# GLA score computation regrouped: decay moved partly onto packed query blocks, fewer and wider score matmuls, new score layout

A Trainium2 kernel in Tile, reviewed for correctness before it was run.

## The reference

~~~python
import jax, jax.numpy as jnp
from jax import lax
import numpy as np
D_MODEL = 2048
BATCH = 1
SEQ = 256
DEPTH = 2
CHUNK = 64
N_MIXERS = 2
EPS = 1e-6
GLA_HEADS = 4
GLA_DK = D_MODEL // 2
GLA_DV = D_MODEL
GLA_DK_HEAD = GLA_DK // GLA_HEADS
GLA_DV_HEAD = GLA_DV // GLA_HEADS
GLA_GATE_RANK = 16
GLA_TAU = 16.0
GLA_IN = 2 * GLA_DK + 2 * GLA_DV + GLA_GATE_RANK
SGU_WIDTH = D_MODEL
SGU_BLOCK = 128
SGU_GROUPS = 8
SGU_GROUP_DIM = SGU_WIDTH // SGU_GROUPS
SGU_IN = 3 * SGU_WIDTH
N_GLA_LAYERS = (DEPTH + 1) // 2
N_SGU_LAYERS = DEPTH // 2
kernel_name = "hybrid_gla_sgu_sandwich_trunk"
def rmsnorm(x, gain):
    xf = x.astype(jnp.float32)
    y = xf * lax.rsqrt(jnp.mean(xf * xf, axis=-1, keepdims=True) + EPS)
    return (y * gain.astype(jnp.float32)).astype(x.dtype)
def gla_mixer(h, w_in, w_gate2, b_gate, o_gain, w_out):
    B, S, _ = h.shape
    nc = S // CHUNK
    proj = h @ w_in
    q, k, v, g, glr = jnp.split(
        proj, [GLA_DK, 2 * GLA_DK, 2 * GLA_DK + GLA_DV, 2 * GLA_DK + 2 * GLA_DV], axis=-1)
    log_a = jax.nn.log_sigmoid((glr @ w_gate2 + b_gate).astype(jnp.float32)) / GLA_TAU
    def to_chunks(t, dh):
        return t.astype(jnp.float32).reshape(B, nc, CHUNK, GLA_HEADS, dh).transpose(1, 0, 3, 2, 4)
    qc = to_chunks(q, GLA_DK_HEAD) * (GLA_DK_HEAD ** -0.5)
    kc = to_chunks(k, GLA_DK_HEAD)
    vc = to_chunks(v, GLA_DV_HEAD)
    la = to_chunks(log_a, GLA_DK_HEAD)
    bcum = jnp.cumsum(la, axis=3)
    b_end = bcum[:, :, :, -1:, :]
    k_dec = kc * jnp.exp(b_end - bcum)
    decay = jnp.exp(b_end[:, :, :, 0, :])
    def step(state, xs):
        q_i, k_i, v_i, d_i = xs
        state = state * d_i[..., None] + jnp.einsum('bhck,bhcv->bhkv', k_i, v_i)
        return state, jnp.einsum('bhck,bhkv->bhcv', q_i, state)
    s0 = jnp.zeros((B, GLA_HEADS, GLA_DK_HEAD, GLA_DV_HEAD), jnp.float32)
    _, o = lax.scan(step, s0, (qc, k_dec, vc, decay))
    o = o.transpose(1, 0, 3, 2, 4).reshape(B, S, GLA_HEADS, GLA_DV_HEAD)
    o = o * lax.rsqrt(jnp.mean(o * o, axis=-1, keepdims=True) + EPS)
    o = o.reshape(B, S, GLA_DV) * o_gain.astype(jnp.float32)
    o = o.astype(h.dtype) * jax.nn.silu(g)
    return o @ w_out
def sgu_mixer(h, w_in, ln_gain, ln_bias, w_spatial, b_spatial, w_out):
    B, S, _ = h.shape
    nb = S // SGU_BLOCK
    proj = h @ w_in
    u, v, g = jnp.split(proj, 3, axis=-1)
    u = jax.nn.gelu(u)
    vf = jax.nn.gelu(v).astype(jnp.float32)
    mu = jnp.mean(vf, axis=-1, keepdims=True)
    var = jnp.mean(jnp.square(vf - mu), axis=-1, keepdims=True)
    vn = (vf - mu) * lax.rsqrt(var + EPS) * ln_gain.astype(jnp.float32) + ln_bias.astype(jnp.float32)
    vn = vn.reshape(B, nb, SGU_BLOCK, SGU_GROUPS, SGU_GROUP_DIM)
    pos_chunk = jnp.arange(SGU_BLOCK) // CHUNK
    mask = pos_chunk[:, None] >= pos_chunk[None, :]
    ws = jnp.where(mask[None], w_spatial, 0).astype(jnp.float32)
    vs = jnp.einsum('gij,bnjgd->bnigd', ws, vn) \
        + b_spatial.astype(jnp.float32).T[None, None, :, :, None]
    vs = vs.reshape(B, S, SGU_WIDTH).astype(h.dtype)
    return (u * vs * jax.nn.silu(g)) @ w_out
def setup_inputs(seed: int = 0) -> dict:
    key = jax.random.key(seed)
    ks = jax.random.split(key, 15)
    f32 = jnp.float32
    nrm = lambda k, shape, scale: jax.random.normal(k, shape, f32) * scale
    return {
        "x": nrm(ks[0], (BATCH, SEQ, D_MODEL), 1.0),
        "norm_pre": 1.0 + nrm(ks[1], (DEPTH, D_MODEL), 0.02),
        "norm_post": 1.0 + nrm(ks[2], (DEPTH, D_MODEL), 0.02),
        "gla_w_in": nrm(ks[3], (N_GLA_LAYERS, D_MODEL, GLA_IN), D_MODEL ** -0.5),
        "gla_w_gate2": nrm(ks[4], (N_GLA_LAYERS, GLA_GATE_RANK, GLA_DK), GLA_GATE_RANK ** -0.5),
        "gla_b_gate": nrm(ks[5], (N_GLA_LAYERS, GLA_DK), 0.1),
        "gla_o_gain": 1.0 + nrm(ks[6], (N_GLA_LAYERS, GLA_DV), 0.02),
        "gla_w_out": nrm(ks[7], (N_GLA_LAYERS, GLA_DV, D_MODEL), GLA_DV ** -0.5),
        "sgu_w_in": nrm(ks[8], (N_SGU_LAYERS, D_MODEL, SGU_IN), D_MODEL ** -0.5),
        "sgu_ln_gain": 1.0 + nrm(ks[9], (N_SGU_LAYERS, SGU_WIDTH), 0.02),
        "sgu_ln_bias": nrm(ks[10], (N_SGU_LAYERS, SGU_WIDTH), 0.02),
        "sgu_w_spatial": nrm(ks[11], (N_SGU_LAYERS, SGU_GROUPS, SGU_BLOCK, SGU_BLOCK), SGU_BLOCK ** -0.5),
        "sgu_b_spatial": 1.0 + nrm(ks[12], (N_SGU_LAYERS, SGU_GROUPS, SGU_BLOCK), 0.1),
        "sgu_w_out": nrm(ks[13], (N_SGU_LAYERS, SGU_WIDTH, D_MODEL), SGU_WIDTH ** -0.5),
    }
def reference(x, norm_pre, norm_post, gla_w_in, gla_w_gate2, gla_b_gate, gla_o_gain,
              gla_w_out, sgu_w_in, sgu_ln_gain, sgu_ln_bias, sgu_w_spatial, sgu_b_spatial,
              sgu_w_out):
    for i in range(DEPTH):
        h = rmsnorm(x, norm_pre[i])
        j = i // N_MIXERS
        if i % N_MIXERS == 0:
            y = gla_mixer(h, gla_w_in[j], gla_w_gate2[j], gla_b_gate[j], gla_o_gain[j], gla_w_out[j])
        else:
            y = sgu_mixer(h, sgu_w_in[j], sgu_ln_gain[j], sgu_ln_bias[j], sgu_w_spatial[j],
                          sgu_b_spatial[j], sgu_w_out[j])
        x = x + rmsnorm(y, norm_post[i])
    return x
_drawn_inputs = setup_inputs
def setup_inputs(seed=0):
    import zlib
    import numpy as np
    out = dict(_drawn_inputs(seed))
    spreads = {}
    factors = {}
    for name, (base, spread) in spreads.items():
        noise = np.random.default_rng([zlib.crc32(name.encode()), seed]).standard_normal(out[name].shape)
        drawn = base * np.exp(spread * noise) if base else spread * noise
        out[name] = __import__('jax').numpy.asarray(drawn.astype(out[name].dtype))
    for name, factor in factors.items():
        out[name] = (out[name] * factor).astype(out[name].dtype)
    return out
~~~

## The kernel before

This version passed the check below.

~~~python
from contextlib import ExitStack
import concourse.bass as bass
import concourse.tile as tile
from concourse import mybir
from concourse.masks import make_identity
from concourse._compat import with_exitstack
F32 = mybir.dt.float32
F32R = mybir.dt.float32r
BF16 = mybir.dt.bfloat16
AF = mybir.ActivationFunctionType
ALU = mybir.AluOpType
PSUM = bass.MemoryType.PSUM
P = 128
EPS = 1e-6
CHUNK = 64
HEADS = 4
RANK = 16
TAU = 16.0
GROUPS = 8
KC = 2
LAG = 5
AHEAD = 4
WARM = 12
FILL = (0, 3, 0, 3)
SLOTS = 22
RAWS = 4
SPLITS = 7
START = (2, 4, 6)
@with_exitstack
def trunk(
    ctx: ExitStack,
    tc: tile.TileContext,
    x: bass.AP,
    norm_pre: bass.AP,
    norm_post: bass.AP,
    gla_w_in: bass.AP,
    gla_w_gate2: bass.AP,
    gla_b_gate: bass.AP,
    gla_o_gain: bass.AP,
    gla_w_out: bass.AP,
    sgu_w_in: bass.AP,
    sgu_ln_gain: bass.AP,
    sgu_ln_bias: bass.AP,
    sgu_w_spatial: bass.AP,
    sgu_b_spatial: bass.AP,
    sgu_w_out: bass.AP,
    out: bass.AP,
):
    nc = tc.nc
    D = x.shape[2]
    KT = D // P
    NT = x.shape[1] // P
    DK = D // 2
    NJ = DK // P
    JH = NJ // HEADS
    DV = D // HEADS
    GD = D // GROUPS
    xf = x[0]
    of = out[0]
    C = CHUNK
    S4 = [P, 4, NT * P]
    const = ctx.enter_context(tc.tile_pool(name="const", bufs=1))
    slots = ctx.enter_context(tc.tile_pool(name="slots", bufs=SLOTS))
    wraw = ctx.enter_context(tc.tile_pool(name="wraw", bufs=RAWS))
    wsp = ctx.enter_context(tc.tile_pool(name="wsp", bufs=SPLITS))
    gains = ctx.enter_context(tc.tile_pool(name="gains", bufs=3))
    work = ctx.enter_context(tc.tile_pool(name="work", bufs=5))
    stat = ctx.enter_context(tc.tile_pool(name="stat", bufs=1))
    acc = ctx.enter_context(tc.tile_pool(name="acc", bufs=4, space=PSUM))
    tps = ctx.enter_context(tc.tile_pool(name="tps", bufs=2, space=PSUM))
    aux = ctx.enter_context(tc.tile_pool(name="aux", bufs=2, space=PSUM))
    def small(name, n=1):
        return stat.tile([P, n], F32, name=name, tag=name)
    def slot(shape, dtype, name):
        return slots.tile(shape, dtype, name=name, tag="slot")
    def w512(name, dtype=F32):
        return work.tile([P, 512], dtype, name=name, tag="w512")
    def load(parts, c, fine):
        w = sum(n for _, _, n in parts)
        raw = wraw.tile([P, KC, w], F32, name="raw", tag="raw")
        at = 0
        for src, c0, n in parts:
            rows = src[c * KC * P : (c + 1) * KC * P, c0 : c0 + n].rearrange("(a p) n -> p a n", p=P)
            for ks in pieces(fine):
                nc.sync.dma_start(raw[:, ks, at : at + n], rows[:, ks, :])
            at += n
        return raw
    def pieces(fine):
        return [slice(k, k + 1) for k in range(KC)] if fine else [slice(0, KC)]
    def split(raw, hi, lo, eng, ks):
        nc.scalar.copy(hi[:, ks], raw[:, ks])
        eng.tensor_tensor(lo[:, ks], raw[:, ks], hi[:, ks].bitcast(F32), op=ALU.subtract)
    NS = KT // KC
    class Stream:
        def __init__(self, groups, boundaries, mid):
            self.mid = mid
            self.groups = groups
            self.steps = [(g, c) for g in range(len(groups)) for c in range(NS)]
            self.raw, self.split, self.ps, self.live = {}, {}, {}, []
            n = len(self.steps)
            self.order = []
            i = 0
            turns = {b * NS + d: LAG for b in boundaries for d in (-LAG, 0)}
            turns.update({d: 2 for d in range(0, NS, 2)})
            while i < n:
                m = turns.get(i, 1)
                self.order += [(i + d, t) for t in range(NT) for d in range(m)]
                i += m
        def load(self, i):
            if i < len(self.steps) and i not in self.raw:
                g, c = self.steps[i]
                self.raw[i] = load(self.groups[g]["parts"], c, i == 0)
        def fetch(self, i):
            if i < len(self.steps) and i not in self.split:
                self.load(i)
                self.parts(i)
                self.divide(i, nc.gpsimd if i in START else nc.vector, slice(0, KC))
        def parts(self, i):
            shape = [P, KC, self.raw[i].shape[2]]
            self.split[i] = [wsp.tile(shape, F32R, name=n, tag=n) for n in ("whi", "wlo")]
        def divide(self, i, eng, ks):
            split(self.raw[i], *self.split[i], eng, ks)
        def start(self, gen):
            if gen is not None:
                self.live.append([0, gen])
        def advance(self):
            for e in list(self.live):
                if e[0] > 0:
                    e[0] -= 1
                    continue
                try:
                    e[0] = (next(e[1]) or 1) - 1
                except StopIteration:
                    self.live.remove(e)
        def part(self, i, t):
            g, c = self.steps[i]
            grp = self.groups[g]
            w = sum(n for _, _, n in grp["parts"])
            if c == 0:
                self.ps[g, t] = acc.tile([P, 512], F32, name="acc", tag="acc")
            pt = self.ps[g, t][:, :w]
            ah, al = grp["lhs"]()
            sl = slice(t * P, (t + 1) * P)
            wh, wl = self.split[i]
            for k in range(KC):
                kt = c * KC + k
                xh, xl = ah[kt // 4][:, kt % 4, sl], al[kt // 4][:, kt % 4, sl]
                nc.tensor.matmul(pt, xh, wh[:, k, :], start=kt == 0, stop=False)
                nc.tensor.matmul(pt, xl, wh[:, k, :], start=False, stop=False)
                nc.tensor.matmul(pt, xh, wl[:, k, :], start=False, stop=kt == KT - 1)
                if k == 0 and (i, t) in self.mid:
                    self.mid[i, t]()
            if t == 0 and c == 2 and "pre" in grp:
                self.start(grp["pre"]())
            if c == NS - 1:
                self.start(grp["done"](t, pt))
        def run(self):
            freed, at = 0, 0
            for i, t in self.order:
                self.part(i, t)
                self.advance()
                if t == NT - 1:
                    freed = i + 1
                at = max(at, i)
                for j in range(at + 1, min(at + (AHEAD if at >= NS else 2), freed + SPLITS - 1) + 1):
                    self.fetch(j)
            while self.live:
                self.advance()
    def split_T(dst, t, c, tp):
        ah, al = dst
        sl = slice(t * P, (t + 1) * P)
        nc.scalar.copy(ah[c][:, :, sl], tp)
        nc.vector.tensor_tensor(al[c][:, :, sl], tp, ah[c][:, :, sl].bitcast(F32), op=ALU.subtract)
    def transpose4(src):
        tp = tps.tile([P, 4, P], F32, name="tp", tag="tp")
        for k in range(4):
            nc.tensor.transpose(tp[:, k, :], src[:, k * P : (k + 1) * P], ident)
        return tp
    def new_T(name):
        return (
            [slot(S4, F32R, f"{name}h{c}") for c in range(4)],
            [slot(S4, F32R, f"{name}l{c}") for c in range(4)],
        )
    def rstd(sumsq, n, name):
        return power(sumsq, 1.0 / n, EPS, name)
    def power(x, by, plus, name):
        ms = small(name + "_ms")
        nc.vector.tensor_scalar(ms, x, by, plus, op0=ALU.mult, op1=ALU.add)
        r = small(name)
        nc.gpsimd.tensor_tensor(r, ms, mhalf, op=ALU.pow)
        return r
    def sumsq(src, dst):
        sq = work.tile([P, 512], BF16, name="sq", tag="sq", bufs=2)
        nc.scalar.activation(sq[:, : src.shape[1]], src, AF.Square, accum_out=dst)
    def row_rstd(src, name):
        ss = small(name + "_ss", 4)
        for c in range(4):
            sumsq(src[:, c * 512 : (c + 1) * 512], ss[:, c : c + 1])
        s1 = small(name + "_s1")
        nc.vector.reduce_sum(s1, ss, axis=mybir.AxisListType.X)
        return rstd(s1, D, name)
    def bcast(vecs, cs):
        g = gains.tile([P, 2, 512], F32, name="gb", tag="gb")
        for i, (v, c) in enumerate(zip(vecs, cs)):
            nc.sync.dma_start(
                g[:, i, :], v[c * 512 : (c + 1) * 512].unsqueeze(0).to_broadcast([P, 512])
            )
        return g
    xs = [const.tile([P, D], F32, name=f"x{t}", tag=f"x{t}") for t in range(NT)]
    vec = const.tile([16, P], F32, name="vec")
    nc.scalar.dma_start(vec, norm_pre[0].rearrange("(a p) -> a p", p=P))
    def load_x(t, c, c0=0, n=512):
        cs = slice(c * 512 + c0, c * 512 + c0 + n)
        nc.sync.dma_start(xs[t][:, cs], xf[t * P : (t + 1) * P, cs])
    ident = const.tile([P, P], F32, name="ident")
    make_identity(nc, ident)
    mhalf = const.tile([P, 1], F32, name="mhalf")
    nc.gpsimd.memset(mhalf, -0.5)
    U = const.tile([P, P + 2], F32, name="U")
    nc.gpsimd.memset(U, 0.0)
    for c in range(2):
        r = slice(c * C, (c + 1) * C)
        nc.gpsimd.memset(U[r, r], 1.0 / TAU)
        nc.gpsimd.affine_select(
            out=U[r, r], in_=U[r, r], pattern=[[-1, C]], compare_op=ALU.is_gt,
            fill=0.0, base=0, channel_multiplier=1,
        )
        nc.gpsimd.memset(U[r, P + c : P + c + 1], 1.0 / TAU)
    gpre0 = const.tile([P, KT], F32, name="gpre0")
    bsp = const.tile([P, GROUPS], F32, name="bsp")
    hT = new_T("hT")
    def make_hT(t, c):
        tp = transpose4(xs[t][:, c * 512 : (c + 1) * 512])
        tmp = w512("ttmp").rearrange("p (a b) -> p a b", b=P)
        gain = gpre0[:, c * 4 : c * 4 + 4].unsqueeze(2).to_broadcast([P, 4, P])
        nc.vector.tensor_tensor(tmp, tp, gain, op=ALU.mult)
        split_T(hT, t, c, tmp)
    def make_first(k0, tp):
        (ah, *_), (al, *_) = hT
        for k in (k0, k0 + 1):
            nc.scalar.activation(ah[:, k, 0:P], tp[:, k - k0, :], AF.Copy, scale=gpre0[:, k : k + 1])
        for k in (k0, k0 + 1):
            nc.vector.scalar_tensor_tensor(
                al[:, k, 0:P], tp[:, k - k0, :], gpre0[:, k : k + 1], ah[:, k, 0:P].bitcast(F32),
                op0=ALU.mult, op1=ALU.subtract,
            )
    W = gla_w_in[0]
    q0, k0, v0, g0, l0 = 0, DK, 2 * DK, 2 * DK + D, 2 * DK + 2 * D
    groups = []
    q, k, la, ek, kd, k2, qT = ([None] * 2 for _ in range(7))
    st = {}
    r0 = [None] * NT
    def q_done(i):
        def f(t, ps):
            if t == 0:
                q[i] = slot([P, NT, 512], F32, f"q{i}")
            if i == 0:
                r0[t] = row_rstd(xs[t], f"r0{t}")
            nc.vector.tensor_scalar(
                q[i][:, t, :], ps, r0[t], float((DK // HEADS) ** -0.5), op0=ALU.mult, op1=ALU.mult
            )
        return f
    for i in range(2):
        groups.append(dict(parts=[(W, q0 + i * 512, 512)], lhs=lambda: hT, done=q_done(i)))
    wg = [None]
    def pre_gate():
        wgr = slot([P, DK], F32, "wgr")
        nc.gpsimd.memset(wgr, 0.0)
        for b in range(4):
            nc.sync.dma_start(wgr[b * 32 : b * 32 + RANK], gla_w_gate2[0])
            nc.sync.dma_start(wgr[b * 32 + RANK : b * 32 + RANK + 1], gla_b_gate)
        wg[0] = slot([P, DK], F32R, "wg")
        yield 8
        nc.scalar.copy(wg[0], wgr)
        for b in (1, 3):
            bs = slice(b * 32, b * 32 + 32)
            nc.vector.tensor_tensor(wg[0][bs], wgr[bs], wg[0][bs].bitcast(F32), op=ALU.subtract)
    groups[1]["pre"] = pre_gate
    G = [const.tile([P, 4, 32], F32, name=f"G{t}", tag=f"G{t}") for t in range(NT)]
    GT = const.tile([P, NT * P], F32R, name="GT")
    for t in range(NT):
        nc.gpsimd.memset(G[t], 0.0)
        nc.gpsimd.memset(G[t][:, 0:2, RANK : RANK + 1], 1.0)
    eS = small("eS", NJ * 4).rearrange("p (j c) -> p j c", c=4)
    dE = small("dE", NJ * 4).rearrange("p (j c) -> p j c", c=4)
    dX = small("dX", NJ * 2).rearrange("p (j c) -> p j c", c=2)
    def gates():
        for t in range(NT):
            gp = aux.tile([P, 512], F32, name="gp", tag="aux")
            nc.tensor.transpose(gp[:, 0:P], G[t].rearrange("p b n -> p (b n)"), ident)
            nc.vector.tensor_copy(GT[:, t * P : (t + 1) * P], gp[:, 0:P])
        for c in range(2):
            la[c] = slot([P, NT, 512], F32, f"la{c}")
            ek[c] = slot(S4, F32, f"ek{c}")
        yield 3
        za = {}
        for t in range(NT):
            for c in range(2):
                zp = aux.tile([P, 512], F32, name="zp", tag="aux")
                nc.tensor.matmul(
                    zp, GT[:, t * P : (t + 1) * P], wg[0][:, c * 512 : (c + 1) * 512], start=True, stop=True
                )
                za[t, c] = w512("za")
                nc.scalar.activation(za[t, c], zp, AF.Abs)
                nc.vector.tensor_scalar(la[c][:, t, :], zp, 0.0, None, op0=ALU.min)
                yield 1
        for a in za.values():
            nc.scalar.activation(a, a, AF.Exp, scale=-1.0)
            yield 1
        for (t, c), a in za.items():
            nc.scalar.activation(a, a, AF.Ln, bias=1.0)
            nc.vector.tensor_tensor(la[c][:, t, :], la[c][:, t, :], a, op=ALU.subtract)
            yield 1
        one = small("one")
        nc.scalar.activation(one, mhalf, AF.Exp)
        yield 3
        for t in range(NT):
            for j0 in range(0, NJ, 2):
                sp = aux.tile([P, 2, P + 2], F32, name="sp", tag="aux")
                for i in range(2):
                    j = j0 + i
                    nc.tensor.matmul(
                        sp[:, i, :], la[j // 4][:, t, (j % 4) * P : (j % 4 + 1) * P], U,
                        start=True, stop=True,
                    )
                jl = j0 % 4
                nc.scalar.activation(
                    ek[j0 // 4][:, jl : jl + 2, t * P : (t + 1) * P], sp[:, :, 0:P], AF.Exp
                )
                nc.vector.tensor_copy(eS[:, j0 : j0 + 2, 2 * t : 2 * t + 2], sp[:, :, P : P + 2])
                yield 1
        nc.scalar.activation(dE, eS, AF.Exp)
        dS = small("dS", NJ)
        nc.vector.tensor_tensor(dS, eS[:, :, 2], eS[:, :, 3], op=ALU.add)
        nc.vector.tensor_copy(dX[:, :, 0], dE[:, :, 2])
        nc.scalar.activation(dX[:, :, 1], dS, AF.Exp)
    A = [None] * 2
    def keys(t):
        a, b = slice(t * P, t * P + C), slice(t * P + C, (t + 1) * P)
        tt = slice(t * P, (t + 1) * P)
        for c in range(2):
            js = slice(c * 4, c * 4 + 4)
            if t == 0:
                kd[c] = slot(S4, F32, f"kd{c}")
                k2[c] = slot(S4, F32, f"k2{c}")
                qT[c] = slot(S4, F32, f"qT{c}")
                A[c] = [slot([P, 2, 3 * P], F32R, f"A{c}{x}") for x in range(2)]
                for x in range(2):
                    nc.gpsimd.memset(A[c][x].bitcast(F32), 0.0)
            kp = transpose4(k[c][:, t, :])
            nc.vector.tensor_tensor(kd[c][:, :, tt], kp, ek[c][:, :, tt], op=ALU.mult)
            nc.gpsimd.tensor_copy(k2[c][:, :, b], kd[c][:, :, b])
            nc.vector.tensor_tensor(
                k2[c][:, :, a], kd[c][:, :, a],
                dE[:, js, 2 * t + 1 : 2 * t + 2].to_broadcast([P, 4, C]), op=ALU.mult,
            )
            yield 1
            qp = transpose4(q[c][:, t, :])
            nc.scalar.copy(qT[c][:, :, tt], qp)
            yield 1
            if t == 1:
                if c == 0:
                    st["qx"] = slot([P, NJ, P], F32, "qx")
                for e in range(2):
                    es = slice(e * C, (e + 1) * C)
                    nc.vector.tensor_tensor(
                        st["qx"][:, js, es], qT[c][:, :, P + e * C : P + (e + 1) * C],
                        dX[:, js, e : e + 1].to_broadcast([P, 4, C]), op=ALU.mult,
                    )
        if t == 1:
            yield 2
            yield from scores()
    def scores():
        for h in range(HEADS):
            sc = aux.tile([P, 512], F32, name="sc", tag="aux")
            for t in range(NT):
                o = t * P
                for jl in range(JH):
                    j = h * JH + jl
                    c, i = j // 4, j % 4
                    nc.tensor.matmul(
                        sc[0:C, o : o + C], kd[c][:, i, o : o + C], qT[c][:, i, o : o + C],
                        start=jl == 0, stop=jl == JH - 1,
                    )
                for jl in range(JH):
                    j = h * JH + jl
                    c, i = j // 4, j % 4
                    nc.tensor.matmul(
                        sc[:, o + C : o + P], k2[c][:, i, o : o + P], qT[c][:, i, o + C : o + P],
                        start=jl == 0, stop=jl == JH - 1,
                    )
            for jl in range(JH):
                j = h * JH + jl
                nc.tensor.matmul(
                    sc[:, 2 * P : 3 * P], k2[j // 4][:, j % 4, 0:P], st["qx"][:, j, :],
                    start=jl == 0, stop=jl == JH - 1,
                )
            ah, al = (A[h // 2][x][:, h % 2, :] for x in range(2))
            def views(a):
                v = a[:, 0 : 2 * P].rearrange("p (t s) -> p t s", s=P)
                return v[0:C, :, 0:C], v[:, :, C:P], a[:, 2 * P : 3 * P]
            for d, l, s in zip(views(ah), views(al), views(sc)):
                nc.scalar.copy(d, s)
                nc.vector.tensor_tensor(l, s, d.bitcast(F32), op=ALU.subtract)
            yield 1
    kcols = [(0, 336), (336, 344), (680, 344)]
    def k_done(i):
        c0, n = kcols[i]
        def f(t, ps):
            if t == 0 and i == 0:
                k[0] = slot([P, NT, 512], F32, "k0")
            if t == 0 and i == 1:
                k[1] = slot([P, NT, 512], F32, "k1")
            if i == 0:
                gf = small(f"gf{t}", RANK)
                nc.vector.tensor_scalar(gf, ps[:, n:], r0[t], None, op0=ALU.mult)
                ghr = stat.tile([P, RANK], F32R, name=f"ghr{t}", tag=f"ghr{t}")
                nc.vector.tensor_copy(ghr, gf)
                for b in (0, 1):
                    nc.vector.tensor_copy(G[t][:, b, 0:RANK], ghr.bitcast(F32))
                for b in (2, 3):
                    nc.vector.tensor_tensor(G[t][:, b, 0:RANK], gf, ghr.bitcast(F32), op=ALU.subtract)
            for c in range(2):
                a, b = max(c0, c * 512), min(c0 + n, (c + 1) * 512)
                if a < b:
                    nc.vector.tensor_scalar(
                        k[c][:, t, a - c * 512 : b - c * 512], ps[:, a - c0 : b - c0], r0[t], None, op0=ALU.mult
                    )
            yield 3
            if i == 0 and t == 1:
                yield from gates()
            if i == 2:
                yield from keys(t)
        return f
    for i, (c0, n) in enumerate(kcols):
        parts = [(W, k0 + c0, n)] + ([(W, l0, RANK)] if i == 0 else [])
        groups.append(dict(parts=parts, lhs=lambda: hT, done=k_done(i)))
    on = [None] * HEADS
    vh, vl = [None] * HEADS, [None] * HEADS
    def v_done(h):
        def f(t, ps):
            if t == 0:
                vh[h] = slot([P, NT, 512], F32R, f"vh{h}")
                vl[h] = slot([P, NT, 512], F32R, f"vl{h}")
                on[h] = slot([P, NT, 512], F32, f"on{h}")
            nc.scalar.activation(vh[h][:, t, :], ps, AF.Copy, scale=r0[t])
            nc.vector.scalar_tensor_tensor(
                vl[h][:, t, :], ps, r0[t], vh[h][:, t, :].bitcast(F32), op0=ALU.mult, op1=ALU.subtract
            )
            og = st["og"][:, h % 2, :]
            yield 4
            op = aux.tile([P, 512], F32, name="op", tag="aux")
            pairs = [(0, 0)] if t == 0 else [(2, 0), (1, 1)]
            ops = []
            for a, s in pairs:
                ah, al = (A[h // 2][x][:, h % 2, a * P : (a + 1) * P] for x in range(2))
                ops += [(ah, vh[h][:, s, :]), (ah, vl[h][:, s, :]), (al, vh[h][:, s, :])]
            for i, (a, b) in enumerate(ops):
                nc.tensor.matmul(op, a, b, start=i == 0, stop=i == len(ops) - 1)
            ss = small(f"oss{h}{t}")
            sumsq(op, ss)
            ro = rstd(ss, DV, f"ro{h}{t}")
            nc.vector.scalar_tensor_tensor(
                on[h][:, t, :], op, ro, og, op0=ALU.mult, op1=ALU.mult
            )
        return f
    def pre_gain(key, vecs, cs):
        def f():
            st[key] = bcast(vecs, cs)
        return f
    for h in range(HEADS):
        grp = dict(parts=[(W, v0 + h * DV, DV)], lhs=lambda: hT, done=v_done(h))
        if h % 2 == 0:
            grp["pre"] = pre_gain("og", [gla_o_gain[0]] * 2, [h, h + 1])
        groups.append(grp)
    def new_T4(key, c, name):
        if key not in st:
            st[key] = ([None] * 4, [None] * 4)
        st[key][0][c] = slot(S4, F32R, f"{name}h{c}")
        st[key][1][c] = slot(S4, F32R, f"{name}l{c}")
    def g_done(h):
        def f(t, ps):
            if t == 0:
                new_T4("ogT", h, "ogT")
            sg = w512("sg")
            nc.scalar.activation(sg, ps, AF.Silu, scale=r0[t])
            nc.vector.tensor_tensor(sg, on[h][:, t, :], sg, op=ALU.mult)
            yield 4
            split_T(st["ogT"], t, h, transpose4(sg))
        return f
    for h in range(HEADS):
        groups.append(dict(parts=[(W, g0 + h * DV, DV)], lhs=lambda: hT, done=g_done(h)))
    def out_groups(key, w_out, gain, name, end, extra=None):
        yg = [None] * 4
        ss = [small(f"{name}ss{t}", 4) for t in range(NT)]
        s3 = [None] * NT
        def done(c):
            def f(t, ps):
                if t == 0:
                    yg[c] = slot([P, NT, 512], F32, f"{name}g{c}")
                sumsq(ps, ss[t][:, c : c + 1])
                if c == 3:
                    r = power(ss[t][:, 3:4], 1.0 / D, s3[t], f"{name}r{t}")
                if extra is not None:
                    extra(t, c, ps)
                def scale():
                    nc.vector.tensor_tensor(yg[c][:, t, :], ps, st[name][:, c % 2, :], op=ALU.mult)
                if c < 3:
                    scale()
                    if c == 2:
                        s1 = small(f"{name}s{t}")
                        nc.vector.reduce_sum(s1, ss[t][:, 0:3], axis=mybir.AxisListType.X)
                        s3[t] = small(f"{name}p{t}")
                        nc.vector.tensor_scalar(s3[t], s1, 1.0 / D, EPS, op0=ALU.mult, op1=ALU.add)
                else:
                    yield from end(t, yg, r, scale)
            return f
        gs = [dict(parts=[(w_out, c * 512, 512)], lhs=lambda: st[key], done=done(c)) for c in range(4)]
        for c in (0, 2):
            gs[c]["pre"] = pre_gain(name, [gain] * 2, [c, c + 1])
        return gs
    def add_y(t, c, yg, r):
        cs = slice(c * 512, (c + 1) * 512)
        nc.vector.scalar_tensor_tensor(
            xs[t][:, cs], yg[c][:, t, :], r, xs[t][:, cs], op0=ALU.mult, op1=ALU.add
        )
    r1 = [None] * NT
    yp, xp = [None] * 4, [None] * 4
    def extra0(t, c, ps):
        if t == 0:
            yp[c] = slot([P, NT, 512], F32, f"yp{c}")
        nc.vector.tensor_tensor(yp[c][:, t, :], ps, st["gq", c // 2][:, c % 2, :], op=ALU.mult)
    def end0(t, yg, r, scale):
        hp = {}
        def add(c):
            if t == 0:
                new_T4("h2", c, "h2")
            hp[c] = w512("hp")
            nc.vector.scalar_tensor_tensor(
                hp[c], yp[c][:, t, :], r, xp[c][:, t, :], op0=ALU.mult, op1=ALU.add
            )
        add(0)
        add(1)
        for c in range(4):
            yield 3 if c == 0 else 1
            split_T(st["h2"], t, c, transpose4(hp[c]))
            if c < 2:
                add(c + 2)
        yield 8 if t == 0 else 2
        scale()
        for c in range(4):
            add_y(t, c, yg, r)
            yield 1
        r1[t] = row_rstd(xs[t], f"r1{t}")
    gs = out_groups("ogT", gla_w_out[0], norm_post[0], "y0", end0, extra0)
    def pre_y0(i):
        def f():
            st["y0"] = bcast([norm_post[0]] * 2, [2 * i, 2 * i + 1])
            st["gp", i] = bcast([norm_pre[1]] * 2, [2 * i, 2 * i + 1])
            yield 6
            st["gq", i] = gains.tile([P, 2, 512], F32, name="gq", tag="gb")
            nc.vector.tensor_tensor(st["gq", i], st["y0"], st["gp", i], op=ALU.mult)
            for c in (2 * i, 2 * i + 1):
                xp[c] = slot([P, NT, 512], F32, f"xp{c}")
                for t in range(NT):
                    yield 1
                    nc.vector.tensor_tensor(
                        xp[c][:, t, :], xs[t][:, c * 512 : (c + 1) * 512],
                        st["gp", i][:, c % 2, :], op=ALU.mult,
                    )
        return f
    for i in range(2):
        gs[2 * i]["pre"] = pre_y0(i)
    groups += gs
    layer1 = len(groups)
    W2 = sgu_w_in[0]
    vg = [None] * 4
    bst = [small(f"bst{t}", 4 * 6).rearrange("p (c s) -> p c s", s=6) for t in range(NT)]
    wsT = [None] * 2
    def spatial_weights():
        wsr = slot([P, GROUPS, P], F32, "wsr")
        nc.sync.dma_start(wsr, sgu_w_spatial[0].rearrange("g i j -> i g j"))
        bs = const.tile([GROUPS, P], F32, name="bs")
        nc.sync.dma_start(bs, sgu_b_spatial[0])
        for x in range(2):
            wsT[x] = slot([P, GROUPS, P], F32R, f"wsT{x}")
        yield 8
        for c in range(GROUPS // 4):
            gs = slice(c * 4, c * 4 + 4)
            wp = transpose4(wsr[:, gs, :].rearrange("p g j -> p (g j)"))
            nc.scalar.copy(wsT[0][:, gs, :], wp)
            nc.vector.tensor_tensor(wsT[1][:, gs, :], wp, wsT[0][:, gs, :].bitcast(F32), op=ALU.subtract)
            yield 2
        for x in range(2):
            nc.gpsimd.memset(wsT[x][C:P, :, 0:C].bitcast(F32), 0.0)
        bp = tps.tile([P, 512], F32, name="bp", tag="tp")
        nc.tensor.transpose(bp[:, 0:GROUPS], bs, ident[0:GROUPS, 0:GROUPS])
        nc.vector.tensor_copy(bsp, bp[:, 0:GROUPS])
    def vg_done(c):
        def f(t, ps):
            if t == 0:
                vg[c] = slot([P, NT, 512], F32, f"vg{c}")
            nc.scalar.activation(vg[c][:, t, :], ps, AF.Gelu_apprx_tanh, scale=r1[t])
            nc.vector.bn_stats(bst[t][:, c, :], vg[c][:, t, :])
            if c == 3:
                mv = small(f"mv{t}", 2)
                nc.vector.bn_aggr(mv, bst[t].rearrange("p c s -> p (c s)"))
                rv = rstd(mv[:, 1:2], 1.0, f"rv{t}")
                st["ln", t] = mv[:, 0:1], rv
        return f
    for c in range(4):
        groups.append(dict(parts=[(W2, D + c * 512, 512)], lhs=lambda: st["h2"], done=vg_done(c)))
    groups[layer1 + 1]["pre"] = spatial_weights
    u = [None] * 4
    def u_done(c):
        def f(t, ps):
            if t == 0:
                u[c] = slot([P, NT, 512], F32, f"u{c}")
            nc.scalar.activation(u[c][:, t, :], ps, AF.Gelu_apprx_tanh, scale=r1[t])
            a = vg[c][:, t, :]
            mu, rv = st["ln", t]
            nc.vector.scalar_tensor_tensor(
                a, a, mu, st["lng"][:, 0, :], op0=ALU.subtract, op1=ALU.mult
            )
            nc.vector.scalar_tensor_tensor(a, a, rv, st["lng"][:, 1, :], op0=ALU.mult, op1=ALU.add)
        return f
    for c in range(4):
        groups.append(
            dict(
                parts=[(W2, c * 512, 512)], lhs=lambda: st["h2"], done=u_done(c),
                pre=pre_gain("lng", [sgu_ln_gain[0], sgu_ln_bias[0]], [c, c]),
            )
        )
    def sg_done(c):
        def f(t, ps):
            if t == 0:
                new_T4("tT", c, "tT")
            sg = w512("sg2")
            nc.scalar.activation(sg, ps, AF.Silu, scale=r1[t])
            uc = u[c][:, t, :]
            nc.vector.tensor_tensor(uc, uc, sg, op=ALU.mult)
            nh, nl = w512("nh", F32R), w512("nl", F32R)
            nc.scalar.copy(nh, vg[c][:, t, :])
            nc.vector.tensor_tensor(nl, vg[c][:, t, :], nh.bitcast(F32), op=ALU.subtract)
            yield 6
            vp = aux.tile([P, 512], F32, name="vp", tag="aux")
            tt = w512("tt")
            for e in range(2):
                g = 2 * c + e
                es = slice(e * GD, (e + 1) * GD)
                wh, wl = wsT[0][:, g, :], wsT[1][:, g, :]
                nc.tensor.matmul(vp[:, es], wh, nh[:, es], start=True, stop=False)
                nc.tensor.matmul(vp[:, es], wh, nl[:, es], start=False, stop=False)
                nc.tensor.matmul(vp[:, es], wl, nh[:, es], start=False, stop=True)
            for e in range(2):
                g = 2 * c + e
                es = slice(e * GD, (e + 1) * GD)
                nc.vector.scalar_tensor_tensor(
                    tt[:, es], vp[:, es], bsp[:, g : g + 1], uc[:, es], op0=ALU.add, op1=ALU.mult
                )
            yield 3
            split_T(st["tT"], t, c, transpose4(tt))
        return f
    for c in range(4):
        groups.append(dict(parts=[(W2, 2 * D + c * 512, 512)], lhs=lambda: st["h2"], done=sg_done(c)))
    def end1(t, yg, r, scale):
        scale()
        for c0, n in ((0, 256), (256, 256), (512, 512), (1024, 512), (1536, 512)):
            cs = slice(c0, c0 + n)
            nc.vector.scalar_tensor_tensor(
                xs[t][:, cs], yg[c0 // 512][:, t, c0 % 512 : c0 % 512 + n], r, xs[t][:, cs],
                op0=ALU.mult, op1=ALU.add,
            )
            nc.sync.dma_start(of[t * P : (t + 1) * P, cs], xs[t][:, cs])
        return ()
    groups += out_groups("tT", sgu_w_out[0], norm_post[1], "y1", end1)
    mid = {(0, 0): lambda: make_hT(1, 0), (1, 0): lambda: make_hT(0, 1)}
    for c in range(1, 4):
        mid[2 * c - 1, 1] = lambda c=c: make_hT(1, c)
        if c < 3:
            mid[2 * c + 1, 0] = lambda c=c: make_hT(0, c + 1)
    s = Stream(groups, [layer1, len(groups)], mid)
    load_x(0, 0, 0, 256)
    s.load(0)
    load_x(0, 0, 256, 256)
    s.load(1)
    load_x(1, 0)
    for c in range(1, 4):
        load_x(0, c)
        if c == 1:
            s.load(2)
            s.load(3)
        load_x(1, c)
    warm = aux.tile([P, 4, P], F32, name="warm", tag="aux")
    def turn(n):
        for i in range(n):
            nc.tensor.transpose(warm[:, i % 4, :], ident, ident)
    turn(WARM)
    vps = aux.tile([P, 512], F32, name="vps", tag="aux")
    nc.tensor.transpose(vps[:, 0:KT], vec, ident[0:KT, 0:KT])
    nc.vector.tensor_copy(gpre0, vps[:, 0:KT])
    s.parts(0)
    tp = [tps.tile([P, 2, P], F32, name="tp", tag="tp") for _ in range(2)]
    for b in range(4):
        nc.tensor.transpose(tp[b // 2][:, b % 2, :], xs[0][:, b * P : (b + 1) * P], ident)
        turn(FILL[b])
    make_first(0, tp[0])
    s.divide(0, nc.vector, slice(0, 1))
    s.divide(0, nc.vector, slice(1, 2))
    make_first(2, tp[1])
    s.fetch(1)
    s.run()
_INS = [
    "x", "norm_pre", "norm_post", "gla_w_in", "gla_w_gate2", "gla_b_gate", "gla_o_gain", "gla_w_out",
    "sgu_w_in", "sgu_ln_gain", "sgu_ln_bias", "sgu_w_spatial", "sgu_b_spatial", "sgu_w_out",
]
_OUTS = [((1, 256, 2048), "float32")]
def kernel(**inputs):
    import numpy as _np
    import concourse.bacc as _bacc
    import concourse.tile as _tile
    from concourse import mybir as _mybir
    from concourse.bass_utils import run_bass_kernel_spmd as _run
    nc = _bacc.Bacc("TRN2", target_bir_lowering=False, num_devices=1)
    arrays, args = {}, []
    for name in _INS:
        a = _np.ascontiguousarray(inputs[name])
        arrays[f"in_{name}_dram"] = a
        args.append(nc.dram_tensor(f"in_{name}_dram", a.shape, _mybir.dt.from_np(a.dtype), kind="ExternalInput").ap())
    for i, (shape, dtype) in enumerate(_OUTS):
        dt = _mybir.dt.from_np(_np.dtype(dtype))
        args.append(nc.dram_tensor(f"out_{i}_dram", shape, dt, kind="ExternalOutput").ap())
    with _tile.TileContext(nc) as tc:
        with tc.manual_schedule():
            trunk(tc, *args)
    r = _run(nc, [arrays], core_ids=[0])
    got = tuple(r.results[0][f"out_{i}_dram"] for i in range(len(_OUTS)))
    return got[0]
~~~

## The change

The change cuts the number of score matmuls per head from ten to six. All query variants of a key block, plain and decayed, are stored side by side in a packed tile `qq` of seven 64-column blocks, so one stationary key block serves up to three query blocks in one pass. Only the first 128 tokens still need decayed keys (`st["k2"]`). For the second 128 tokens, the decay of chunk 3 is applied to the queries, and `views` selects the valid part of each product for the `A` tiles.

~~~diff
--- before.py
+++ after.py
@@ -246,9 +246,10 @@
             )
     W = gla_w_in[0]
     q0, k0, v0, g0, l0 = 0, DK, 2 * DK, 2 * DK + D, 2 * DK + 2 * D
     groups = []
-    q, k, la, ek, kd, k2, qT = ([None] * 2 for _ in range(7))
+    q, k, la, ek, kd = ([None] * 2 for _ in range(5))
+    qq = [None] * (NJ // 2)
     st = {}
     r0 = [None] * NT
     def q_done(i):
         def f(t, ps):
@@ -341,66 +342,60 @@
         for c in range(2):
             js = slice(c * 4, c * 4 + 4)
             if t == 0:
                 kd[c] = slot(S4, F32, f"kd{c}")
-                k2[c] = slot(S4, F32, f"k2{c}")
-                qT[c] = slot(S4, F32, f"qT{c}")
-                A[c] = [slot([P, 2, 3 * P], F32R, f"A{c}{x}") for x in range(2)]
+                if c == 0:
+                    st["k2"] = slot([P, NJ, P], F32, "k2")
+                for m in (2 * c, 2 * c + 1):
+                    qq[m] = slot([P, 2, 7, C], F32, f"qq{m}")
+                A[c] = [slot([P, 2, 4 * P], F32R, f"A{c}{x}") for x in range(2)]
                 for x in range(2):
                     nc.gpsimd.memset(A[c][x].bitcast(F32), 0.0)
             kp = transpose4(k[c][:, t, :])
             nc.vector.tensor_tensor(kd[c][:, :, tt], kp, ek[c][:, :, tt], op=ALU.mult)
-            nc.gpsimd.tensor_copy(k2[c][:, :, b], kd[c][:, :, b])
-            nc.vector.tensor_tensor(
-                k2[c][:, :, a], kd[c][:, :, a],
-                dE[:, js, 2 * t + 1 : 2 * t + 2].to_broadcast([P, 4, C]), op=ALU.mult,
-            )
+            if t == 0:
+                nc.gpsimd.tensor_copy(st["k2"][:, js, C:P], kd[c][:, :, b])
+                nc.vector.tensor_tensor(
+                    st["k2"][:, js, 0:C], kd[c][:, :, a],
+                    dE[:, js, 1:2].to_broadcast([P, 4, C]), op=ALU.mult,
+                )
             yield 1
-            qp = transpose4(q[c][:, t, :])
-            nc.scalar.copy(qT[c][:, :, tt], qp)
+            qp = transpose4(q[c][:, t, :]).rearrange("p j (e s) -> p j e s", s=C)
+            for m in (2 * c, 2 * c + 1):
+                x = 2 * (m % 2)
+                nc.scalar.copy(qq[m][:, :, 4 * t : 4 * t + 2, :], qp[:, x : x + 2])
             yield 1
             if t == 1:
-                if c == 0:
-                    st["qx"] = slot([P, NJ, P], F32, "qx")
-                for e in range(2):
-                    es = slice(e * C, (e + 1) * C)
+                for m in (2 * c, 2 * c + 1):
+                    j2 = slice(2 * m, 2 * m + 2)
                     nc.vector.tensor_tensor(
-                        st["qx"][:, js, es], qT[c][:, :, P + e * C : P + (e + 1) * C],
-                        dX[:, js, e : e + 1].to_broadcast([P, 4, C]), op=ALU.mult,
+                        qq[m][:, :, 2:4, :], qq[m][:, :, 4:6, :],
+                        dX[:, j2, :].unsqueeze(3).to_broadcast([P, 2, 2, C]), op=ALU.mult,
+                    )
+                    nc.vector.tensor_tensor(
+                        qq[m][:, :, 6, :], qq[m][:, :, 5, :],
+                        dE[:, j2, 3:4].to_broadcast([P, 2, C]), op=ALU.mult,
                     )
         if t == 1:
             yield 2
             yield from scores()
     def scores():
         for h in range(HEADS):
             sc = aux.tile([P, 512], F32, name="sc", tag="aux")
-            for t in range(NT):
-                o = t * P
-                for jl in range(JH):
-                    j = h * JH + jl
-                    c, i = j // 4, j % 4
-                    nc.tensor.matmul(
-                        sc[0:C, o : o + C], kd[c][:, i, o : o + C], qT[c][:, i, o : o + C],
-                        start=jl == 0, stop=jl == JH - 1,
-                    )
-                for jl in range(JH):
-                    j = h * JH + jl
-                    c, i = j // 4, j % 4
-                    nc.tensor.matmul(
-                        sc[:, o + C : o + P], k2[c][:, i, o : o + P], qT[c][:, i, o + C : o + P],
-                        start=jl == 0, stop=jl == JH - 1,
-                    )
-            for jl in range(JH):
-                j = h * JH + jl
-                nc.tensor.matmul(
-                    sc[:, 2 * P : 3 * P], k2[j // 4][:, j % 4, 0:P], st["qx"][:, j, :],
-                    start=jl == 0, stop=jl == JH - 1,
-                )
+            hs = range(h * JH, (h + 1) * JH)
+            for out, lhs, cols in (
+                (sc[0:C, 0:C], lambda j: kd[j // 4][:, j % 4, 0:C], slice(0, 1)),
+                (sc[:, C : 4 * C], lambda j: st["k2"][:, j, :], slice(1, 4)),
+                (sc[:, 4 * C : 7 * C], lambda j: kd[j // 4][:, j % 4, P : 2 * P], slice(4, 7)),
+            ):
+                for j in hs:
+                    rhs = qq[j // 2][:, j % 2, cols, :].rearrange("p e s -> p (e s)")
+                    nc.tensor.matmul(out, lhs(j), rhs, start=j == hs[0], stop=j == hs[-1])
             ah, al = (A[h // 2][x][:, h % 2, :] for x in range(2))
-            def views(a):
-                v = a[:, 0 : 2 * P].rearrange("p (t s) -> p t s", s=P)
-                return v[0:C, :, 0:C], v[:, :, C:P], a[:, 2 * P : 3 * P]
-            for d, l, s in zip(views(ah), views(al), views(sc)):
+            def views(a, late):
+                own = a.rearrange("p (t s) -> p t s", s=2 * P)
+                return own[0:C, :, 0:C], a[:, C : 2 * P], a[0:C, late : late + C], a[C:P, 5 * C : 6 * C]
+            for d, l, s in zip(views(ah, 5 * C), views(al, 5 * C), views(sc, 6 * C)):
                 nc.scalar.copy(d, s)
                 nc.vector.tensor_tensor(l, s, d.bitcast(F32), op=ALU.subtract)
             yield 1
     kcols = [(0, 336), (336, 344), (680, 344)]
@@ -449,9 +444,9 @@
             )
             og = st["og"][:, h % 2, :]
             yield 4
             op = aux.tile([P, 512], F32, name="op", tag="aux")
-            pairs = [(0, 0)] if t == 0 else [(2, 0), (1, 1)]
+            pairs = [(0, 0)] if t == 0 else [(1, 0), (2, 1)]
             ops = []
             for a, s in pairs:
                 ah, al = (A[h // 2][x][:, h % 2, a * P : (a + 1) * P] for x in range(2))
                 ops += [(ah, vh[h][:, s, :]), (ah, vl[h][:, s, :]), (al, vh[h][:, s, :])]
~~~

## The check

The check is the build for the chip, then a run in the instruction-level simulator with its race detector on. The run must end, and the outputs must be finite and agree with the reference within bounds. The ways it can end:

A. it passes
B. a data race: two accesses to the same memory (SBUF, PSUM or DRAM) that nothing orders, a PSUM bank conflict among them
C. a semaphore race: a wait that different increments can meet, or an increment or clear that is not ordered with a wait and can change what the wait sees
D. deadlock or hang: instructions wait on each other for ever, whether the build finds the cycle, the simulator stops, or the run times out
E. NaN or inf turns up in an output or on the way
F. wrong values: finite, but they differ from the reference by more than the check allows
G. a read of memory that was never written or still holds another tile's data, or an access out of bounds
H. the build refuses the kernel: no space, an operand or instruction that the hardware rules do not allow, or a check of the builder such as low-precision accumulation
I. the chip stops the program with an error

## The review, before the run

**Algebra of the blocks.** `qq[m]` holds, for j = 2m and 2m+1, the blocks q0, q1, q2·d2, q3·d2d3, q2, q3, q3·d3.
- The copy writes blocks `4 * t : 4 * t + 2`, so t=0 fills 0–1 and t=1 fills 4–5.
- `dX` carries d2 and d2·d3 and fills 2–3. `dE[:, j2, 3:4]` is d3 and fills 6.
- `x = 2 * (m % 2)` picks local j 0–1 or 2–3, which matches `qq[j // 2][:, j % 2, ...]` in `scores`.
- `st["k2"]` is (k0·d1, k1). Against blocks 1–3 it gives d1 and 1 for q1, d1d2 and d2 for q2, and d1d2d3 and d2d3 for q3. All are as the scan requires.
- `kd` of t=1 against blocks 4–6 gives q2·k2, q3·k3 and q3·d3·k2 where wanted. The unwanted products are never copied.

**`A` layout.** With `s=2 * P`, `own[0:C, :, 0:C]` is columns 0:64 and 256:320, which are blocks 0 and 4. `a[:, C : 2 * P]` is blocks 1–3. The late view moves source block 6 into destination block 5 on rows 0:C, and rows C:P of block 5 are copied directly. Rows C:P of blocks 0 and 4 keep the memset zero. The new `pairs`, (0,0), (1,0) and (2,1), read columns 0:128, 128:256 and 256:384 against the right value halves.

**Unwritten reads.** `sc[C:P, 0:C]` and columns 448:512 are never written, and no view reads them. All seven `qq` blocks and all of `st["k2"]` are written before `scores`.

**PSUM bits.** Three groups share one bank, each starting with `start=j == hs[0]` and ending before the next begins. The Trainium skill's PSUM page says a start clears bits and keeps data, so closed groups survive. The old code relied on the same sequence. The widest output is 192 columns, ending at 448 of 512.

**Slots, the place of least trust.** There are 22. When `keys(0)` begins, 14 are live: hT 8, q 2, k 2, ek 2. The gate generator ends about five advances earlier, so `la` and `wg` are gone. By first write, in generator order:
- t=0, c=0: A00, A01, kd0, k2 give 18.
- Next advance: qq0 and qq1 give 20. Then `keys(1)` makes the last reads of k0 and ek0, giving 18.
- Next: A10, A11, kd1 give 21. The last read of q0 gives 20.
- Next: qq2 and qq3 give 22, exactly full. Then k1 and ek1 are released.

Counting at the `tile()` calls would reach 23, but a slot is taken at first write. The old peak was also 22, when `qx` was written. The scores finish about three advances before `v_done` allocates, as before.

**Slot size.** `qq` needs 3584 bytes. `st["k2"]` and the wider `A` need 4096, equal to the existing maximum, so SBUF does not grow.

**Operand rules.** The multiply into `qq[m][:, :, 2:4, :]` has three free dimensions per operand. The skill's page on DVE scalar operands gives tensor_tensor three 3-D patterns, and partitions are counted apart, so it fits. Source and destination blocks are disjoint. The rhs merge `"p e s -> p (e s)"` is contiguous. The view at partition 64 has all its operands at 64, and only one input is in PSUM.

**Ordering.** Every new access is to a Tile tile, so the waits are generated. GpSimd and VectorE write disjoint halves of `st["k2"]`. ScalarE's blocks 4–5 are written before VectorE reads them and before PE reads `qq`.

**Leftovers and numerics.** No use of the old `k2` list, `qT` or `st["qx"]` remains. The loop variable `out` is local to `scores`. Matmuls stay F32 and the decay factors are the same ones, so rounding hardly changes.

Chances: A 90, B 1, C 0.5, D 3, E 0.5, F 2, G 1, H 2, I 0.
Forecast: A

## The result

The version passed the check. It also gave the right result on a Trainium2 chip.

## Why

The version passed the check and gave the right result on the chip. No run with a part left out is shown, so the reasons below come from the code. Every slip named is not run.

**Decay bookkeeping.** The reference applies a chunk's decay to the state before adding that chunk's keys, then reads it with that chunk's query.
- Query chunk 3 therefore needs k2·d3, k1·d2·d3 and k0·d1·d2·d3.
- `st["k2"]` holds k0·d1 beside plain k1. `qq[m][:, :, 2:4, :]` holds q2·d2 and q3·d2·d3, from `dX`. Their products carry each factor once.
- For k2 the factor d3 sits in block 6, written with `dE[:, j2, 3:4]`, because the stationary operand is now `kd` of the second 128 tokens, which does not carry d3 for k2.
- Had that multiply used column 2 of `dE`, the values would have been finite and wrong.

**Moving scores into `A`.** The third product fills columns 256 to 447 of `sc`, three query blocks for both key chunks.
- Only some of it is valid. `views(sc, 6 * C)` reads rows 0:C of block 6, and `views(ah, 5 * C)` and `views(al, 5 * C)` put them in rows 0:C of block 5. Rows C:P of block 5 go straight across.
- With 5 * C on the source side too, k2 against q3 would have lost its d3, giving finite wrong values.
- Rows C:P of blocks 0 and 4 hold products a query must not see, or nothing written. `own[0:C, :, 0:C]` leaves them out, and `nc.gpsimd.memset(A[c][x].bitcast(F32), 0.0)` gives `A` zeros there. Without that memset the value matmuls would read unwritten rows.
- `pairs` became `[(1, 0), (2, 1)]` to match: columns 128:256 meet the first half of the values, 256:384 the second. The old pair order would have mixed the halves.

**PSUM groups.** The three groups in `sc` run one after the other, with `start=j == hs[0], stop=j == hs[-1]`. A later start clears written-bits over the whole bank, in the quadrants it writes, but leaves closed data alone. Had the loop over `j` been outside the loop over the three products, the second and third starts would have cleared bits that an open group still needed, and that group's second matmul would have overwritten its first.

**Slots.** There are 22, and the tightest point uses all of them.
- With 14 live at the start of `keys(0)`, four first writes give 18. `qq[0]` and `qq[1]` give 20, and the last reads of `k[0]` and `ek[0]` bring it to 18.
- `A[1]`'s two tiles and `kd[1]` give 21. The last read of `q[0]`, in `keys(1)`, brings 20. `qq[2]` and `qq[3]` then give 22.
- The yield between the key part and the query part of `keys` makes this fit. Suppose `qq[2]` and `qq[3]` had been first written beside `A[1]`. The writer of the 23rd tile, in `keys(0)`, would stand earlier in code than the last read of `q[0]` in `keys(1)`. That writer would wait for a slot released only by later code.

**Size and ordering.** `st["k2"]` and the wider `A` take 4096 bytes per partition, equal to `S4`. All changed accesses are to pool tiles, so the waits are generated.

**Not settled.** The pass gives no error margin. It confirms that the slots suffice, but not the exact count at each step.

## On a chip

A simulator pass alone leaves open whether PSUM bits on silicon act as modelled. The Trainium skill's PSUM page gives one bit per 32-partition quadrant and column, and the 64-row output `sc[0:C, 0:C]` fills whole quadrants, so no inactive partitions arise. The chip run gave the right result, which closes the question for that run; other runs or timings are not shown.

## The review in hindsight

The forecast, A, was right. The deciding step was the slot count: "qq2 and qq3 give 22, exactly full." It counted at first writes rather than at the `tile()` calls, where the same code reaches 23, and it placed the last read of `q[0]` before the writes of `qq[2]` and `qq[3]`. Counting at the calls would have suggested a deadlock that does not exist.

The second deciding step was following each of the seven query blocks through `sc` into `A`, including the move of block 6 into block 5. That closed the wrong-value case with indices rather than by resemblance to the old code.

No real flaw appears. The slot passage states the order of `keys(0)` and `keys(1)` within an advance without quoting the loop `for e in list(self.live)`, which is what fixes it.

## What to carry to other kernels

When a decay or scale moves from one matmul operand to the other, write out the full factor for every pair of blocks and check that each appears once. When scores are packed more widely, list the rows and columns that are written, those copied out, and those that must stay zero. When tiles of one tag are added or merged, count live slots at first writes in code order, across interleaved generators, and find the last access that frees each one.
